# A change to a kernel

A Trainium2 kernel in Tile for eight cores. Each change is traced through the code before it is run; then its result is given, and at the end why.

## The reference

~~~python
import math
import jax, jax.numpy as jnp
from jax import lax
import numpy as np
D_MODEL = 2048
BATCH = 1
SEQ = 256
DEPTH = 2
N_A_LAYERS = DEPTH // 2
N_B_LAYERS = DEPTH - N_A_LAYERS
CONV_WIDTH = 31
HEAD_DIM = 128
N_HEADS = D_MODEL // HEAD_DIM
N_KV_HEADS = 4
GROUP = N_HEADS // N_KV_HEADS
WINDOWS = (128, 512, 2048)
DILATIONS = (1, 4, 16)
BLOCK = 128
PAD_UNIT = math.lcm(*DILATIONS) * BLOCK
ROPE_THETA = 500000.0
ROT_DIM = HEAD_DIM // 4
D_FF = 4 * D_MODEL
NORM_EPS = 1e-6
LN_EPS = 1e-5
kernel_name = "yoco_conformer_dilated_hybrid"
def rmsnorm(x, g):
    x32 = x.astype(jnp.float32)
    y = x32 * lax.rsqrt(jnp.mean(x32 * x32, axis=-1, keepdims=True) + NORM_EPS)
    return (y * g.astype(jnp.float32)).astype(x.dtype)
def layernorm(x, g, b):
    x32 = x.astype(jnp.float32)
    mu = jnp.mean(x32, axis=-1, keepdims=True)
    xc = x32 - mu
    var = jnp.mean(xc * xc, axis=-1, keepdims=True)
    y = xc * lax.rsqrt(var + LN_EPS) * g.astype(jnp.float32) + b.astype(jnp.float32)
    return y.astype(x.dtype)
def rope_tables(seq):
    pos = jnp.arange(seq, dtype=jnp.float32)
    inv = ROPE_THETA ** (-jnp.arange(0, ROT_DIM, 2, dtype=jnp.float32) / ROT_DIM)
    ang = pos[:, None] * inv[None, :]
    return jnp.cos(ang), jnp.sin(ang)
def partial_rope(x, cos, sin):
    half = ROT_DIM // 2
    shape = (1, x.shape[1]) + (1,) * (x.ndim - 3) + (half,)
    c = cos.reshape(shape).astype(x.dtype)
    s = sin.reshape(shape).astype(x.dtype)
    x1 = x[..., :half]
    x2 = x[..., half:ROT_DIM]
    return jnp.concatenate([x1 * c - x2 * s, x2 * c + x1 * s, x[..., ROT_DIM:]], axis=-1)
def conformer_conv(y, w_in, b_in, w_dw, b_dw, ln_g, ln_b, w_out, b_out):
    u = y @ w_in + b_in
    a, gate = jnp.split(u, 2, axis=-1)
    u = a * jax.nn.sigmoid(gate)
    u = lax.conv_general_dilated(
        u, w_dw[:, None, :], window_strides=(1,), padding=[(CONV_WIDTH - 1, 0)],
        dimension_numbers=("NWC", "WIO", "NWC"), feature_group_count=u.shape[-1]) + b_dw
    u = jax.nn.silu(layernorm(u, ln_g, ln_b))
    return u @ w_out + b_out
def sq_relu_mlp(y, w_in, w_out):
    h = jax.nn.relu(y @ w_in)
    return (h * h) @ w_out
def shared_kv(h, g, w_kv, cos, sin):
    B, S, _ = h.shape
    kv = rmsnorm(h, g) @ w_kv
    k, v = jnp.split(kv, 2, axis=-1)
    k = partial_rope(k.reshape(B, S, N_KV_HEADS, HEAD_DIM), cos, sin)
    v = v.reshape(B, S, N_KV_HEADS, HEAD_DIM)
    return k, v
def _with_prev_block(t):
    prev = jnp.pad(t[:, :-1], ((0, 0), (1, 0)) + ((0, 0),) * (t.ndim - 2))
    return jnp.concatenate([prev, t], axis=2)
def dilated_branch(q, k, v, dil, steps):
    B, Sp, KVH, G, hd = q.shape
    n = Sp // dil // BLOCK
    qb = q.reshape(B, n, BLOCK, dil, KVH, G, hd)
    kw = _with_prev_block(k.reshape(B, n, BLOCK, dil, KVH, hd))
    vw = _with_prev_block(v.reshape(B, n, BLOCK, dil, KVH, hd))
    s = jnp.einsum("bncrhgd,bnkrhd->bnrhgck", qb, kw,
                   preferred_element_type=jnp.float32) * (1.0 / math.sqrt(hd))
    c = jnp.arange(BLOCK)[:, None]
    j = jnp.arange(2 * BLOCK)[None, :]
    dist = c + BLOCK - j
    band = (dist >= 0) & (dist <= steps)
    first = (jnp.arange(n) == 0)[:, None, None]
    valid = band[None] & ~(first & (j < BLOCK)[None])
    s = jnp.where(valid[None, :, None, None, None], s, -jnp.inf)
    m = jnp.max(s, axis=-1, keepdims=True)
    p = jnp.exp(s - m)
    l = jnp.sum(p, axis=-1, keepdims=True)
    o = jnp.einsum("bnrhgck,bnkrhd->bncrhgd", p.astype(v.dtype), vw)
    l_t = jnp.transpose(l[..., 0], (0, 1, 5, 2, 3, 4))
    lse = jnp.transpose((m + jnp.log(l))[..., 0], (0, 1, 5, 2, 3, 4))
    o = o.astype(jnp.float32) / l_t[..., None]
    return o.reshape(B, Sp, KVH, G, hd), lse.reshape(B, Sp, KVH, G)
def dilated_mixture(q, k, v):
    S = q.shape[1]
    Sp = -(-S // PAD_UNIT) * PAD_UNIT
    pad = Sp - S
    q = jnp.pad(q, ((0, 0), (0, pad), (0, 0), (0, 0), (0, 0)))
    k = jnp.pad(k, ((0, 0), (0, pad), (0, 0), (0, 0)))
    v = jnp.pad(v, ((0, 0), (0, pad), (0, 0), (0, 0)))
    outs, lses = [], []
    for win, dil in zip(WINDOWS, DILATIONS):
        o, lse = dilated_branch(q, k, v, dil, win // dil)
        outs.append(o)
        lses.append(lse)
    w = jax.nn.softmax(jnp.stack(lses, axis=0), axis=0)
    o = jnp.einsum("ibshg,ibshgd->bshgd", w, jnp.stack(outs, axis=0))
    return o[:, :S].astype(q.dtype)
def dilated_attn_layer(y, k, v, w_q, w_o, cos, sin):
    B, S, _ = y.shape
    q = partial_rope((y @ w_q).reshape(B, S, N_KV_HEADS, GROUP, HEAD_DIM), cos, sin)
    o = dilated_mixture(q, k, v)
    return o.reshape(B, S, N_HEADS * HEAD_DIM) @ w_o
def setup_float32(seed: int = 0) -> dict:
    key = jax.random.key(0)
    ks = jax.random.split(key, 20)
    D = D_MODEL
    f32 = jnp.float32
    def nrm(k, shape, scale):
        return jax.random.normal(k, shape, f32) * scale
    return {
        "x": nrm(ks[0], (BATCH, SEQ, D), 1.0),
        "norm_mix": 1.0 + nrm(ks[1], (DEPTH, D), 0.01),
        "norm_mlp": 1.0 + nrm(ks[2], (DEPTH, D), 0.01),
        "conv_w_in": nrm(ks[3], (N_A_LAYERS, D, 2 * D), D ** -0.5),
        "conv_b_in": nrm(ks[4], (N_A_LAYERS, 2 * D), 0.02),
        "conv_w_dw": nrm(ks[5], (N_A_LAYERS, CONV_WIDTH, D), CONV_WIDTH ** -0.5),
        "conv_b_dw": nrm(ks[6], (N_A_LAYERS, D), 0.02),
        "conv_ln_g": 1.0 + nrm(ks[7], (N_A_LAYERS, D), 0.01),
        "conv_ln_b": nrm(ks[8], (N_A_LAYERS, D), 0.02),
        "conv_w_out": nrm(ks[9], (N_A_LAYERS, D, D), D ** -0.5),
        "conv_b_out": nrm(ks[10], (N_A_LAYERS, D), 0.02),
        "kv_norm": 1.0 + nrm(ks[11], (D,), 0.01),
        "w_kv": nrm(ks[12], (D, 2 * N_KV_HEADS * HEAD_DIM), D ** -0.5),
        "attn_w_q": nrm(ks[13], (N_B_LAYERS, D, N_HEADS * HEAD_DIM), D ** -0.5),
        "attn_w_o": nrm(ks[14], (N_B_LAYERS, N_HEADS * HEAD_DIM, D), (N_HEADS * HEAD_DIM) ** -0.5),
        "mlp_w_in": nrm(ks[15], (DEPTH, D, D_FF), D ** -0.5),
        "mlp_w_out": nrm(ks[16], (DEPTH, D_FF, D), D_FF ** -0.5),
        "final_norm": 1.0 + nrm(ks[17], (D,), 0.01),
    }
def reference_float32(x, norm_mix, norm_mlp, conv_w_in, conv_b_in, conv_w_dw, conv_b_dw,
              conv_ln_g, conv_ln_b, conv_w_out, conv_b_out, kv_norm, w_kv,
              attn_w_q, attn_w_o, mlp_w_in, mlp_w_out, final_norm):
    S = x.shape[1]
    cos, sin = rope_tables(S)
    h = x
    k_sh = None
    v_sh = None
    for layer in range(DEPTH):
        y = rmsnorm(h, norm_mix[layer])
        if layer < N_A_LAYERS:
            a = layer
            h = h + conformer_conv(y, conv_w_in[a], conv_b_in[a], conv_w_dw[a], conv_b_dw[a],
                                   conv_ln_g[a], conv_ln_b[a], conv_w_out[a], conv_b_out[a])
        else:
            j = layer - N_A_LAYERS
            h = h + dilated_attn_layer(y, k_sh, v_sh, attn_w_q[j], attn_w_o[j], cos, sin)
        h = h + sq_relu_mlp(rmsnorm(h, norm_mlp[layer]), mlp_w_in[layer], mlp_w_out[layer])
        if layer == N_A_LAYERS - 1:
            k_sh, v_sh = shared_kv(h, kv_norm, w_kv, cos, sin)
    return rmsnorm(h, final_norm)
_drawn_inputs = setup_float32
def setup_float32(seed=0):
    import zlib
    import numpy as np
    out = dict(_drawn_inputs(seed))
    spreads = {}
    factors = {'norm_mix': 8.0,
     'norm_mlp': 5.094,
     'conv_b_in': 4.06,
     'conv_ln_g': 7.894,
     'conv_ln_b': 4.591,
     'conv_b_out': 2.69,
     'kv_norm': 34.566,
     'final_norm': 32.13,
     'conv_b_dw': 4.216}
    for name, (base, spread) in spreads.items():
        noise = np.random.default_rng([zlib.crc32(name.encode()), seed]).standard_normal(out[name].shape)
        drawn = base * np.exp(spread * noise) if base else spread * noise
        out[name] = __import__('jax').numpy.asarray(drawn.astype(out[name].dtype))
    for name, factor in factors.items():
        out[name] = (out[name] * factor).astype(out[name].dtype)
    return out
def setup_inputs():
    return {k: jnp.asarray(v).astype(jnp.bfloat16) for k, v in setup_float32(0).items()}
def reference(**inputs):
    out = reference_float32(**{k: v.astype(jnp.float32) for k, v in inputs.items()})
    return jax.tree.map(lambda v: v.astype(jnp.bfloat16), out)
~~~

## The kernel

This version passes the check below. Parts that the changes do not touch are left out, as marked.

~~~python
import math
import numpy as np
import concourse.bass as bass
from concourse import mybir
BF = mybir.dt.bfloat16
F16 = mybir.dt.float16
F32 = mybir.dt.float32
I32 = mybir.dt.int32
ACT = mybir.ActivationFunctionType
OP = mybir.AluOpType
AX = mybir.AxisListType
ALL = ("core_a", "core_b", "hbm")
# ... lines 13 to 61 left out
def kernel(tc, ins, outs):
# ... lines 63 to 68 left out
    with ExitStack() as st:
# ... lines 70 to 78 left out
        def load(dst, src_):
            i = nc.sync.dma_start(out=dst, in_=src_)
# ... lines 81 to 86 left out
        early = mp.tile([128, 16384], BF, name="mw", tag="mw")
        xs = [early[:, 2048 * h: 2048 * h + 2048] for h in range(2)]
        xT = early[:, 4096:8192].bitcast(F16).rearrange("p (k t) -> p k t", k=16)
# ... lines 90 to 97 left out
        src = ins["conv_w_in"][0, :, :].rearrange("(k p) (two r c) -> p k two r c", p=128, two=2, r=8)
        for q in range(4):
            for two in (1, 0):
                load(wci[:, 4 * q: 4 * q + 4, two, :], src[:, 4 * q: 4 * q + 4, two, bass.ds(pid, 1), :])
# ... lines 102 to 132 left out
        blank = early[:, 12288:12800]
        nc.vector.memset(blank, 0.0)
        warm_bank = pt.tile([128, 512], F32, name="warm", tag="ptr")
        def warm(n, cols=512):
            for _ in range(n):
# ... lines 138 to 156 left out
        nc.gpsimd.dma_start(
            out=colsB[0:4, :],
            in_=ins["conv_b_in"][0, :].rearrange("(two r t p) -> r two t p", two=2, r=8, p=128)[bass.ds(pid, 1), :, :, :])
# ... lines 160 to 183 left out
        art = [[recv([128, 2, 8, 64], f"ar{h}{t}") for t in range(2)] for h in range(2)]
        ar = [[art[h][c // 2][:, c % 2, :, :] for c in range(4)] for h in range(2)]
        orr = [[art[h][t][:].rearrange("p c r f -> p (c r f)").rearrange("p (r a) -> p r a", r=8) for t in range(2)] for h in range(2)]
        sr = [[recv([128, 8, 4 if i == 0 else 3 if (h, i) == (1, 4) else 2], f"sr{h}_{i}", F32) for i in range(5)] for h in range(2)]
# ... lines 188 to 191 left out
        def allgather(dst, src_):
            s = cc.sems[nsem[0]]
            nsem[0] += 1
            inc = cc.remote_dma_broadcast_einops(dst, src_, remote_sem=s, repeat="R p a -> S p R a")
            cc.wait_inc(s, inc, acquire=[dst])
        def allgather2(dst, src_, dst2, src2):
            s = cc.sems[nsem[0]]
            nsem[0] += 1
            inc = cc.remote_dma_broadcast_einops(dst, src_, remote_sem=s, repeat="R p a -> S p R a")
            inc += cc.remote_dma_broadcast_einops(dst2, src2, remote_sem=s, repeat="R p a -> S p R a")
            cc.wait_inc(s, inc, acquire=[dst, dst2])
        def alltoall(dst, src_):
            s = cc.sems[nsem[0]]
            nsem[0] += 1
            inc = cc.remote_dma_broadcast_einops(dst, src_, remote_sem=s, rearrange="R p S f -> S p R f")
            cc.wait_inc(s, inc, acquire=[dst])
# ... lines 208 to 226 left out
        scale = [None, None]
        def set_scale(h, n16):
            s = cp.tile([128, 2], F32, name=f"scale{h}", tag=f"scale{h}", bufs=3)
            nc.vector.tensor_scalar(out=s[:, 0:1], in0=n16[:], scalar1=0.0625, scalar2=1.0, op0=OP.mult, op1=OP.min)
            nc.vector.reciprocal(out=s[:, 1:2], in_=s[:, 0:1])
            scale[h] = s
        def row_of(col):
            p = pt.tile([128, 128], F32, name="prow", tag="ptr")
            mm(p[:], col.broadcast_to([128, 128]), idf[:], True, True)
            r = kp.tile([128, 128], F32, name="rowb", bufs=3)
            nc.scalar.activation(out=r[:], in_=p[:], func=ACT.Copy)
            return r
        def cols_of(raw, n, name):
            p = pt.tile([128, n], BF, name="pcol", tag="ptr")
            nc.tensor.transpose(p[:], raw[:], idb[0:n, 0:n])
            c = cp.tile([128, n], F32, name=name)
            nc.vector.tensor_copy(out=c[:], in_=p[:])
            return c
        gx = cols_of(colsA, 16, "gx")
        dwc = cp.tile([128, 4, 16], BF, name="dwc")
        diag = wp.tile([128, 4, 16, 64], BF, name="diag", tag="diag")
        def diags(g, e):
            e.tensor_tensor(out=diag[:, g, :, :], in0=pair[:].unsqueeze(1).broadcast_to([128, 16, 64]),
                            in1=dwc[:, g, :].unsqueeze(2).broadcast_to([128, 16, 64]), op=OP.mult)
        def transpose_x(h, k):
            p = pt.tile([128, 4, 128], BF, name="ptx", tag="ptr")
            for j in range(4):
                nc.tensor.transpose(p[:, j, :], xs[h][:, 128 * (k + j): 128 * (k + j) + 128], idb[:])
            return lambda whole=False: evacuate_x(h, k, p, whole)
        def evacuate_x(h, k, p, whole=False):
            if whole:
                nc.vector.tensor_tensor(out=xT[:, k: k + 4, 128 * h: 128 * h + 128], in0=p[:],
                                        in1=gx[:, k: k + 4].unsqueeze(2).broadcast_to([128, 4, 128]), op=OP.mult)
                return
            for j in range(4):
                dst, col = xT[:, k + j, 128 * h: 128 * h + 128], gx[:, k + j: k + j + 1]
                if k % 8:
                    nc.scalar.activation(out=dst, in_=p[:, j, :], func=ACT.Copy, scale=col)
                else:
                    nc.vector.tensor_scalar(out=dst, in0=p[:, j, :], scalar1=col, scalar2=None, op0=OP.mult)
# ... lines 267 to 276 stand in the diff
            nc.vector.scalar_tensor_tensor(out=w[:], in0=ssx[:, 0:1], scalar=-1.0, in1=ssx[:, 1:2], op0=OP.mult, op1=OP.subtract)
            yield
            nc.vector.tensor_scalar(out=w[:], in0=w[:], scalar1=EPS, scalar2=None, op0=OP.subtract)
            yield
            y = kp.tile([128, 1], F32, name="nwt")
            t = kp.tile([128, 1], F32, name="nwt2")
            nc.vector.tensor_scalar(out=y[:].bitcast(I32), in0=w[:].bitcast(I32), scalar1=-0.5,
                                    scalar2=float(0x5F3759DF - 2 ** 30), op0=OP.mult, op1=OP.add)
            yield
            for c in (3.0, 12.0):
                nc.vector.scalar_tensor_tensor(out=t[:], in0=w[:], scalar=y[:], in1=y[:], op0=OP.mult, op1=OP.mult)
                yield
                nc.vector.scalar_tensor_tensor(out=y[:], in0=t[:], scalar=c, in1=y[:], op0=OP.add, op1=OP.mult)
                yield
            rxs[h] = kp.tile([128, 1], F32, name="ratio")
            nc.vector.tensor_scalar(out=rxs[h][:], in0=y[:], scalar1=0.0625, scalar2=None, op0=OP.mult)
            yield
            set_scale(h, y)
            yield
        KORD = list(range(0, 16, 2)) + list(range(1, 16, 2))
        SC = 1.0 / math.sqrt(128.0)
        kvT = cp.tile([128, 2, 2, 128], F16, name="kvT")
        vv = cp.tile([128, 2, 128], F16, name="vv")
        def ktile(buf, k):
            return buf[k % 2][:, k // 2, :]
        def glu(h, t, pa, pg, row):
            g = kp.tile([128, 128], F32, name="gl", tag="gl", bufs=6)
            nc.vector.tensor_tensor(out=g[:], in0=pg, in1=row[:], op=OP.mult)
            nc.scalar.activation(out=g[:], in_=g[:], func=ACT.Sigmoid, bias=cb[:, 2 + t: 3 + t])
            a = kp.tile([128, 128], F32, name="al", tag="gl", bufs=6)
            nc.vector.tensor_tensor(out=a[:], in0=pa, in1=row[:], op=OP.mult)
            def fin():
                for q in range(2):
                    own, far = slice(64 * q, 64 * q + 64), slice(64 - 64 * q, 128 - 64 * q)
                    s0 = 32 + 128 * h
                    nc.vector.scalar_tensor_tensor(out=u[own, 2 * t + q, s0 - q: s0 - q + 128], in0=a[own, :], scalar=cb[own, t: t + 1],
                                                   in1=g[own, :], op0=OP.add, op1=OP.mult)
                    nc.scalar.activation(out=u[far, 2 * t + q, s0 - 1 + q: s0 + 127 + q], in_=u[own, 2 * t + q, s0 - q: s0 - q + 128],
                                         func=ACT.Copy)
            return fin
        def norm_scale(h, t):
            y = kp.tile([128, 128], F16, name="y16", bufs=3)
            nc.vector.tensor_scalar(out=y[:], in0=res[h][:, 128 * t: 128 * t + 128], scalar1=scale[h][:, 0:1], scalar2=None, op0=OP.mult)
            return y
        def norm_pay(y, t, gain):
            q = pt.tile([128, 128], F16, name="ptr", tag="ptr")
            nc.tensor.transpose(q[:], y[:], idh[:])
            pay = kp.tile([128, 128], F16, name="pay", tag="pay", bufs=4)
            if gain is None:
                nc.vector.tensor_copy(out=pay[:], in_=q[:])
            else:
                nc.vector.tensor_scalar(out=pay[:], in0=q[:], scalar1=gain[:, t: t + 1], scalar2=None, op0=OP.mult)
            return pay
        def square_sum(h, t, ss):
            sq = kp.tile([128, 128], F32, name="sq", tag="gl", bufs=6)
            nc.scalar.activation(out=sq[:], in_=res[h][:, 128 * t: 128 * t + 128], func=ACT.Square, accum_out=ss[:, t: t + 1])
        def norm_ratio(h, i, between=None, first=None):
            tot = kp.tile([128, 1], F32, name="tot")
            nc.vector.tensor_reduce(out=tot[:], in_=sr[h][i][:, :, 0:2], axis=AX.XY, op=OP.add)
            n16 = rms16(tot[:], between)
            rc = kp.tile([128, 1], F32, name="ratio")
            nc.vector.tensor_scalar(out=rc[:], in0=n16[:], scalar1=scale[h][:, 1:2], scalar2=0.0625, op0=OP.mult, op1=OP.mult)
            first and first(rc)
            set_scale(h, n16)
            return rc
        def bank():
# ... lines 343 to 349 stand in the diff
                for _ in x_rstd_steps(0, ssx):
                    pass
                rx = rxs[0]
                yield
                pu = [bank() for _ in range(4)]
                for q in range(3):
                    for m in (2, 3, 0, 1):
                        for k in range(4 * q, 4 * q + 4):
                            mm(pu[m][:, 0:128], wci[:, k, m // 2, 128 * (m % 2): 128 * (m % 2) + 128], xT[:, k, 0:128], k == 0, False)
                yield
                fins = []
                for t in range(2):
                    for m in (2 + t, t):
                        for k in range(12, 16):
                            mm(pu[m][:, 0:128], wci[:, k, m // 2, 128 * t: 128 * t + 128], xT[:, k, 0:128], False, k == 15)
                    if t == 0:
                        row = row_of(rx[:])
                    fins.append(glu(0, t, pu[t][:, 0:128], pu[2 + t][:, 0:128], row))
                for k in (0, 4, 8):
# ... lines 369 to 388 stand in the diff
                    ps.append(p)
                for _ in rx_steps[1]:
                    pass
                row = row_of(rxs[1][:])
                fins = [glu(1, t, ps[t][:, 0:128], ps[t][:, 128:256], row) for t in range(2)]
                for fin in fins:
                    fin()
            yield
            ps = [bank() for _ in range(2)]
            ss = kp.tile([128, 4], F32, name="ss4")
            for t in range(2):
                o = ps[t][:, 0:128]
                mm(o, ones[:], brow[:, 0, 128 * t: 128 * t + 128], True, False)
                for q in range(2):
                    for n in range(16):
                        s0 = 128 * h + 2 * n + 2
                        mm(o[:, 64 * q: 64 * q + 64], u[:, 2 * t + q, s0: s0 + 128], diag[:, 2 * t + q, n, :], False, q == 1 and n == 15)
                    yield
# ... lines 407 to 419 stand in the diff
            w = kp.tile([128, 1], F32, name="rstd")
            nc.vector.scalar_tensor_tensor(out=w[:], in0=tot[:, 0:1], scalar=tot[:, 0:1], in1=tot[:, 1:2], op0=OP.mult, op1=OP.subtract)
            nc.vector.tensor_scalar(out=w[:], in0=w[:], scalar1=0.0, scalar2=LN_EPS * 2048.0 * 2048.0, op0=OP.min, op1=OP.subtract)
            mu = kp.tile([128, 1], F32, name="mu")
            nc.vector.tensor_scalar(out=mu[:], in0=tot[:, 0:1], scalar1=1.0 / 2048, scalar2=None, op0=OP.mult)
            r = inv_sqrt(w, other)
            nmr = kp.tile([128, 1], F32, name="nmr")
            nc.vector.scalar_tensor_tensor(out=nmr[:], in0=mu[:], scalar=-1.0, in1=r[:], op0=OP.mult, op1=OP.mult)
            zs = [kp.tile([128, 128], F16, name="z", tag="z", bufs=4) for _ in range(2)]
            nc.vector.tensor_scalar(out=zs[0][:], in0=ps[0][:, 0:128], scalar1=mu[:], scalar2=r[:], op0=OP.subtract, op1=OP.mult)
            nc.scalar.activation(out=zs[1][:], in_=ps[1][:, 0:128], func=ACT.Identity, scale=r[:], bias=nmr[:])
            yield
            vs = []
            for t in range(2):
                q = pt.tile([128, 128], F16, name="ptr", tag="ptr")
                nc.tensor.transpose(q[:], zs[t][:], idh[:])
                v = kp.tile([128, 128], F32, name="al", tag="gl", bufs=6)
                if t:
                    nc.scalar.activation(out=v[:], in_=q[:], func=ACT.Identity, scale=lng[:, 1:2], bias=cb[:, 7:8])
                else:
                    nc.vector.tensor_scalar(out=v[:], in0=q[:], scalar1=lng[:, 0:1], scalar2=cb[:, 6:7], op0=OP.mult, op1=OP.add)
                sv = kp.tile([128, 128], F32, name="gl", tag="gl", bufs=6)
                vs.append((v, sv))
            for v, sv in vs:
                nc.scalar.activation(out=sv[:], in_=v[:], func=ACT.Sigmoid)
            for t in range(2):
                pay = kp.tile([128, 128], F16, name="pay", tag="pay", bufs=4)
                nc.vector.tensor_tensor(out=pay[:], in0=vs[t][0][:], in1=vs[t][1][:], op=OP.mult)
                allgather(yr[0][h][t][:], pay[:])
            yield
            yield from proj_norm(h, 1, yr[0][h], wco, brow[:, 1, :], xown[:, h, :], cb[:, 8:10], yr[1][h])
        def proj_norm(h, i, buf, w, bias_row, old, gain, dst):
            p = bank()
            if bias_row is not None:
                mm(p[:, 0:256], ones[:], bias_row, True, False)
            for n, k in enumerate(KORD):
                if n == 8 and bias_row is None:
                    yield "oa"
                mm(p[:, 0:256], ktile(buf, k), w[:, k, :], n == 0 and bias_row is None, n == 15)
            ss = kp.tile([128, 2], F32, name="ss2")
            for t in range(2):
                cs = slice(128 * t, 128 * t + 128)
                nc.vector.tensor_tensor(out=res[h][:, cs], in0=p[:, cs], in1=old[:, cs], op=OP.add)
            ys = [norm_scale(h, t) for t in range(2)]
            for t in range(2):
                square_sum(h, t, ss)
            yield "ob"
            pays = [norm_pay(ys[t], t, gain) for t in range(2)]
            allgather(dst[0][:], pays[0][:])
            allgather2(dst[1][:], pays[1][:], sr[h][i][:], ss[:])
            yield "pay"
        ratios = {}
        def mlp(h, i, win, wout, buf, last):
            hid = kp.tile([128, 8, 128], F16, name="hid")
            def relu_square(g, p):
                rl = kp.tile([128, 4, 128], F32, name="rl", tag="f2k", bufs=2)
# ... lines 476 to 482 stand in the diff
                    pbs.append(bank()[:].rearrange("p (m t) -> p m t", m=4))
                for n, k in enumerate(KORD):
                    if n == 8:
                        yield f"f{f}a"
                    mm(pbs[-1][:, f % 4, :], win[:, k, 128 * f: 128 * f + 128], ktile(buf, k), n == 0, n == 15)
                if f == ratio_at:
                    ratios[h] = norm_ratio(h, i)
                if f == row_at:
                    row = row_of(ratios[h][:])
# ... lines 492 to 499 stand in the diff
                return wout[:, k, :].rearrange("p (s c) -> p s c", s=8)[:, s0: s1, 64 * c: 64 * c + 64]
            def reduce(c):
                red = kp.tile([128, 64], F32, name="red")
                nc.vector.tensor_reduce(out=red[:], in_=ar[h][c].rearrange("p r c -> p c r"), axis=AX.X, op=OP.add)
                rs = res[h][:, 64 * c: 64 * c + 64]
                nc.vector.tensor_tensor(out=rs, in0=rs, in1=red[:], op=OP.add)
            def while_sending(t):
                if h == 0:
                    some_q(4 if t == 0 else 1)
            def send(t):
                if last:
                    cs = slice(128 * t, 128 * t + 128)
                    f = kp.tile([128, 128], BF, name="fin", bufs=4)
                    nc.vector.tensor_tensor(out=f[:], in0=res[h][:, cs], in1=gfin[:, cs], op=OP.mult)
                    square_sum(h, t, ss)
                    if t:
                        allgather(sr[h][4][:], ss[:])
                    allgather(yr[0][h][t][:].bitcast(BF), f[:])
                else:
                    y = norm_scale(h, t)
                    while_sending(t)
                    pay = norm_pay(y, t, None)
                    square_sum(h, t, ss)
                    if t:
# ... lines 524 to 572 stand in the diff
                nc.vector.tensor_tensor(out=f[:, 0:64], in0=res[h][:, cs], in1=gfin[:, cs], op=OP.mult)
                sq = kp.tile([128, 128], F32, name="sq", tag="gl", bufs=6)
                nc.scalar.activation(out=sq[:, 0:64], in_=res[h][:, cs], func=ACT.Square, accum_out=ss[:, 1:2])
                allgather(yr[0][h][1][:, :, 0:64].bitcast(BF), f[:, 0:64])
                cs = slice(192, 256)
                banks = [bank() for _ in range(2)]
                for b in banks:
                    mm(b[:, 0:64], idf[:], res[h][:, cs], True, False)
                for b in banks:
                    for r in range(8):
                        mm(b[:, 0:64], idh[:], ar[h][3][:, r, :], False, r == 7)
                nc.scalar.activation(out=sq[:, 64:128], in_=banks[0][:, 0:64], func=ACT.Square, accum_out=ss[:, 2:3])
                nc.vector.tensor_tensor(out=f[:, 64:128], in0=banks[1][:, 0:64], in1=gfin[:, cs], op=OP.mult)
                allgather(sr[h][4][:], ss[:])
                allgather(yr[0][h][1][:, :, 64:128].bitcast(BF), f[:, 64:128])
            else:
                reduce(3)
                send(1)
            yield "s1"
        def attn(h):
            def rotation(dst, src_, tab, n):
                def table(a, b):
                    return tab[:, 64 * h + a: 64 * h + b].unsqueeze(1).broadcast_to([128, n, b - a])
                ta = kp.tile([128, 2, 32], F32, name="ta")
                tb = kp.tile([128, 2, 32], F32, name="tb")
                yield nc.vector.tensor_tensor(out=ta[:, 0:n, :], in0=src_[:, :, 0:32], in1=table(0, 32), op=OP.mult)
                yield nc.vector.tensor_tensor(out=tb[:, 0:n, 0:16], in0=src_[:, :, 16:32], in1=table(32, 48), op=OP.mult)
                yield nc.vector.tensor_tensor(out=tb[:, 0:n, 16:32], in0=src_[:, :, 0:16], in1=table(48, 64), op=OP.mult)
                yield nc.vector.tensor_tensor(out=dst[:, :, 0:32], in0=ta[:, 0:n, :], in1=tb[:, 0:n, :], op=OP.add)
            pkv = pt.tile([128, 1, 128], F32, name="pkv", tag="ptr")
            p = bank()
            def kv_mm(ns):
                for n in ns:
                    mm(pkv[:, 0, :], ktile(yr[0][h], KORD[n]), wqkv[:, KORD[n], 256:384], n == 0, n == 15)
            def q_mm(ns):
                for n in ns:
                    mm(p[:, 0:256], ktile(yr[0][h], KORD[n]), wqkv[:, KORD[n], 0:256], n == 0, n == 15)
            kv_mm(range(8))
            yield "kva"
            q_mm(range(8))
            yield "qa"
            kv_mm(range(8, 16))
            kr = kp.tile([128, 1, 128], F32, name="kr", tag="gl", bufs=6)
            nc.scalar.activation(out=kr[:, :, 32:128], in_=pkv[:, :, 32:128], func=ACT.Copy)
            turn = rotation(kr, pkv, rope_kv, 1)
            count = [0]
            def between():
                count[0] += 1
                if count[0] > 4:
                    next(turn, None)
            kq = kp.tile([128, 1, 128], F16, name="kq", tag="z", bufs=4)
            def scaled_kq(rc):
                for _ in turn:
# ... lines 626 to 639 left out
            psb = bank()
# ... lines 641 to 646 left out
            nc.scalar.activation(out=qf[:], in_=pv[:, :, 0:32], func=ACT.Copy, scale=rc[:])
            qk = kp.tile([128, 2, 128], F16, name="qk")
            nc.scalar.activation(out=qk[:, :, 32:128], in_=pv[:, :, 32:128], func=ACT.Copy, scale=rc[:])
            for _ in rotation(qk, qf, rope, 2):
# ... lines 651 to 657 left out
            nc.vector.tensor_copy(out=kvT[:, h, :, :].unsqueeze(2),
                                  in_=yr[1][h][0][:].rearrange("p (two g) d -> p two g d", two=2)[:, :, bass.ds(pid // 2, 1), :])
# ... lines 660 to 664 left out
            nc.scalar.activation(out=vv[:, h, :], in_=pvt[:], func=ACT.Copy)
# ... lines 666 to 671 left out
            for j in range(2):
                nc.scalar.activation(out=pe[:, j, 0:nk], in_=ps[:, j, 0:nk], func=ACT.Exp, scale=SC, bias=nm[:, j: j + 1],
# ... lines 674 to 678 left out
            for j in range(2):
# ... lines 680 to 682 left out
                if j:
                    nc.scalar.activation(out=pT[j][:, 0: h + 1, :], in_=pp[:, 0: h + 1, :], func=ACT.Copy)
# ... lines 685 to 687 left out
            for j in range(2):
# ... lines 689 to 692 left out
                if j:
                    nc.scalar.activation(out=pay[:], in_=o[:], func=ACT.Copy)
# ... lines 695 to 698 left out
            yield from proj_norm(h, 3, orr[h], wo, None, res[h], cb[:, 10:12], yr[1][h])
        def finish(h):
            tot = kp.tile([128, 1], F32, name="tot")
            nc.vector.tensor_reduce(out=tot[:], in_=sr[h][4][:], axis=AX.XY, op=OP.add)
            rc = kp.tile([128, 1], F32, name="ratio")
            nc.scalar.activation(out=rc[:], in_=tot[:], func=ACT.Sqrt, scale=1.0 / 2048, bias=eps[:])
            nc.vector.reciprocal(out=rc[:], in_=rc[:])
            ob = kp.tile([128, 8, 2, 128], BF, name="ob", tag="part")
            for i, (t, r0, r1) in enumerate(((0, 5, 8), (0, 0, 2), (1, 0, 2), (0, 2, 5), (1, 2, 5), (1, 5, 8))):
                rs = slice(r0, r1)
                dst, src_ = ob[:, rs, t, :], yr[0][h][t][:, rs, :].bitcast(BF)
                if i == 0:
                    nc.scalar.activation(out=dst, in_=src_, func=ACT.Copy, scale=rc[:])
                else:
                    nc.vector.tensor_scalar(out=dst, in0=src_, scalar1=rc[:], scalar2=None, op0=OP.mult)
            for r0, r1, eng in ((0, 2, nc.sync), (2, 5, nc.sync), (5, 8, nc.scalar)):
                eng.dma_start(out=out[0, 128 * h: 128 * h + 128, 256 * r0: 256 * r1],
                              in_=ob[:, r0: r1, :, :].rearrange("p r t c -> p (r t c)"))
        def run(gens, order):
            for ch in order:
                next(gens[int(ch)], None)
        def go(gen, name):
            for got in gen:
                if got == name:
                    return
            raise ValueError(name)
        conv_gen = [conv(0), conv(1)]
        run(conv_gen, "0")
        pdw = pt.tile([128, 4, 16], BF, name="pdw", tag="ptr")
        for g in range(4):
            nc.tensor.transpose(pdw[:, g, :], dwr[:, g, :, :].rearrange("n s c -> n (s c)"), idb[0:16, 0:16])
        nc.vector.tensor_copy(out=dwc[:], in_=pdw[:])
        diags(0, nc.vector)
        for g in range(1, 4):
            diags(g, nc.gpsimd)
        run(conv_gen, "00")
        cb = cols_of(colsB, 16, "cb")
        lng = cp.tile([128, 2], F32, name="lng")
        nc.vector.tensor_scalar(out=lng[:], in0=cb[:, 4:6], scalar1=128.0, scalar2=None, op0=OP.mult)
        run(conv_gen, "0")
        run(conv_gen, "0001")
# ... lines 740 to 763 stand in the diff
        load_cols(wo, ins["attn_w_o"][0, :, :])
        wide[0] = False
        win1 = load_in(1)
        wout1 = load_out(1)
        gfin = cp.tile([128, 256], BF, name="gfin")
        load(gfin[:], ins["final_norm"][:].rearrange("(o c) -> o c", o=1).broadcast_to([128, 256]))
        cq = cols_of(colsC, 32, "cq")
        wqkv = wp.tile([128, 16, 384], F16, name="wqkv", tag="wci")
        def scale_kv(ks):
            for k in ks:
                nc.scalar.activation(out=wqkv[:, k, 256:384], in_=wraw[:, k, 256:384], func=ACT.Copy, scale=cq[:, 16 + k: 17 + k])
        unscaled = list(range(16))
        def some_q(n=1):
            for k in unscaled[:n]:
                nc.vector.tensor_scalar(out=wqkv[:, k, 0:256], in0=wraw[:, k, 0:256], scalar1=cq[:, k: k + 1], scalar2=None, op0=OP.mult)
            del unscaled[:n]
        go(mA, "c03")
# ... lines 781 to 787 stand in the diff
        scale_kv(range(8, 12))
# ... lines 789 to 804 stand in the diff
        go(mB, "c12")
# ... lines 806 to 812 stand in the diff
        go(nA, "f2")
        go(mB, "s1")
        ratios[0] = norm_ratio(0, 3)
        go(b, "q")
        go(nA, "f3a")
        go(b, "k")
        go(nA, "f3")
        go(b, "m")
        go(nA, "f4")
        go(b, "qT")
        go(nA, "f5")
        go(b, "s")
        go(nA, "f7")
        go(b, "p")
        go(nA, "c00")
        go(b, "o")
        go(nA, "c21")
        go(b, "ob")
        go(nA, "c02")
        go(b, "pay")
        go(nA, "s0")
        go(nB, "f2")
        nc.scalar.preload_act_table(ACT.Sqrt)
        go(nA, "s1")
        go(nB, "f4")
        finish(0)
        go(nB, "s1")
        finish(1)
~~~

## The check

Each version is built for the chip and then run in the instruction-level simulator with its race detector on. The run must end, and the outputs must be finite and agree with the reference within bounds. A version can fail by a data race, a semaphore race, a deadlock, NaN or inf, wrong values, a read of memory that it has not written, or a refusal by the build. The simulator fills memory that was never written with NaN and refuses most reads of bytes that still belong to an earlier tile. Tile gives a tile its slot at its first write; tiles of one tag take their slots in the order in which the code first writes them, while other ready work may be reordered; a deadlock over slots is found when the kernel is built.

## Change 1, to the kernel above

~~~diff
--- before.py
+++ after.py
@@ -267,10 +267,12 @@
         def x_square(h):
             ssx = kp.tile([128, 2], F32, name="ssx")
             for c in range(2):
+                if c and h:
+                    yield ssx
                 sqx = early[:, 8192 + 2048 * h + 1024 * c: 9216 + 2048 * h + 1024 * c]
                 nc.scalar.activation(out=sqx, in_=xs[h][:, 1024 * c: 1024 * c + 1024], func=ACT.Square,
                                      scale=1.0 / math.sqrt(2048.0), accum_out=ssx[:, c: c + 1])
-            return ssx
+            yield ssx
         rx_steps, rxs, early_x = {}, {}, []
         def x_rstd_steps(h, ssx):
             w = kp.tile([128, 1], F32, name="rstd")
@@ -343,7 +345,7 @@
             return pm.tile([128, 512], F32, name="pmm", tag="pmm")
         def conv(h):
             if h == 0:
-                ssx = x_square(0)
+                ssx = next(x_square(0))
                 for k in range(0, 16, 4):
                     transpose_x(0, k)()
                 yield
@@ -369,20 +371,24 @@
                     early_x.append(transpose_x(1, k))
                 for fin in fins:
                     fin()
-                early_x[0](True)
-                early_x[1]()
-                early_x[2](True)
+                for ev in early_x:
+                    ev(True)
+                squares = x_square(1)
+                next(squares)
             else:
                 early_x.append(transpose_x(1, 12))
                 yield
                 early_x[3](True)
-                rx_steps[1] = x_rstd_steps(1, x_square(1))
+                for _ in range(4):
+                    next(rx_steps[1])
                 yield
                 ps = []
                 for t in range(2):
                     p = bank()
                     for two in (1, 0):
                         for k in range(16):
+                            if k == 8 and t and not two:
+                                yield
                             mm(p[:, 128 * two: 128 * two + 128], wci[:, k, two, 128 * t: 128 * t + 128], xT[:, k, 128:256], k == 0, k == 15)
                         if two == 0 or t:
                             yield
@@ -407,13 +413,13 @@
                 nc.vector.tensor_reduce(out=ss[:, t: t + 1], in_=o, axis=AX.X, op=OP.add)
                 sq = kp.tile([128, 128], F32, name="sq", tag="gl", bufs=6)
                 nc.scalar.activation(out=sq[:], in_=o, func=ACT.Square, scale=math.sqrt(2048.0), accum_out=ss[:, 2 + t: 3 + t])
+                if t == 0 and h == 0:
+                    rx_steps[1] = x_rstd_steps(1, next(squares))
                 if t:
                     allgather(sr[h][0][:], ss[:])
                     yield
-            later = [0]
             def other():
-                later[0] += 1
-                if h == 0 and later[0] > 2:
+                if h == 0:
                     next(rx_steps[1], None)
             tot = kp.tile([128, 2], F32, name="tot2")
             nc.vector.tensor_reduce(out=tot[:], in_=sr[h][0][:].rearrange("p r (j t) -> p j r t", j=2), axis=AX.XY, op=OP.add)
@@ -476,7 +482,7 @@
                 nc.vector.scalar_tensor_tensor(out=rl[:], in0=p, scalar=0.0, in1=row[:].unsqueeze(1).broadcast_to([128, 4, 128]),
                                                op0=OP.max, op1=OP.mult)
                 nc.scalar.activation(out=hid[:, 4 * g: 4 * g + 4, :], in_=rl[:], func=ACT.Square, scale=0.25)
-            ratio_at, row_at, relu_at = (None, 4, 5) if h != last else (3, 5, 5)
+            ratio_at, row_at, relu_at = (None, 4, 6 if h else 5) if h != last else (3, 5, 5)
             pbs = []
             for f in range(8):
                 if f % 4 == 0:
@@ -492,8 +498,8 @@
                 if f == relu_at:
                     relu_square(0, pbs[0])
                 yield f"f{f}"
-            relu_square(1, pbs[1])
-            yield "r"
+            if last or not h:
+                relu_square(1, pbs[1])
             part = kp.tile([128, 4, 8, 64], F16, name="part", tag="part")
             ss = kp.tile([128, 3], F32, name="ss3") if last and h else kp.tile([128, 2], F32, name="ss2")
             def wk(k, c, s0, s1):
@@ -524,49 +530,53 @@
                         allgather2(yr[0][h][1][:], pay[:], sr[h][2][:], ss[:])
                     else:
                         allgather(yr[0][h][0][:], pay[:])
-            early_k = 3 if h == 0 else 0
             outb = [None] * 5
-            def out_mm(c, ks):
-                for k in ks:
+            def out_mm(c, q):
+                for k in range(2 * q, 2 * q + 2):
                     if k == 0:
-                        outb[c] = bank()[:, 0: 512 if c < 3 else 256].rearrange("p (s c) -> p s c", c=64)
-                    w = wk(k, c, 0, 8) if c < 3 else wk(k, 3, 4 * (c - 3), 4 * (c - 3) + 4)
+                        outb[c] = bank()[:, 0: 256 if c == 4 or (last and c == 3) else 512].rearrange("p (s c) -> p s c", c=64)
+                    if last and c >= 3:
+                        w = wk(k, 3, 4 * (c - 3), 4 * (c - 3) + 4)
+                    else:
+                        w = wk(k, c, 0, 8)
                     mm(outb[c], hid[:, k, :], w, k == 0, k == 7)
-            for c in range(early_k):
-                for q in range(2):
-                    out_mm(c, range(2 * q, 2 * q + 2))
-                    yield f"c{c}{q}"
-            for c in range(3):
-                for q in range(2 if c < early_k else 0, 4):
-                    out_mm(c, range(2 * q, 2 * q + 2))
-                    if q < 3:
-                        yield f"c{c}{q}"
-                p = outb[c]
-                nc.scalar.activation(out=part[:, c, :, :], in_=p, func=ACT.Copy, scale=16.0)
+            def exchange(c):
+                nc.scalar.activation(out=part[:, c, :, :], in_=outb[c], func=ACT.Copy, scale=16.0)
                 alltoall(ar[h][c], part[:, c, :, :])
                 if c:
                     reduce(c - 1)
-                yield f"c{c}3"
-            for half in range(2):
-                out_mm(3 + half, range(4))
-                yield f"h{half}a"
-                out_mm(3 + half, range(4, 8))
-                p = outb[3 + half]
-                dst = part[:, 3, 4 * half: 4 * half + 4, :]
-                if half:
-                    nc.scalar.activation(out=dst, in_=p, func=ACT.Copy, scale=16.0)
-                    alltoall(ar[h][3], part[:, 3, :, :])
-                    if not last:
-                        yield "h1"
-                    send(0)
-                    reduce(2)
-                    yield "s0"
-                else:
-                    if last:
+            if last:
+                early = [(c, q) for c in range(3) for q in range(2)] if h == 0 else []
+                order = early + [(c, q) for c in range(3) for q in range(4) if (c, q) not in early]
+            elif h == 0:
+                order = [(c, q) for c in range(3) for q in range(2)] + [(3, 0), (3, 1)] + [(c, q) for q in (2, 3) for c in range(4)]
+            else:
+                order = [(c, q) for c in range(4) for q in range(4)]
+            for c, q in order:
+                out_mm(c, q)
+                if q == 3:
+                    exchange(c)
+                yield f"c{c}{q}"
+                if (h, last, c, q) == (1, False, 0, 1):
+                    relu_square(1, pbs[1])
+                    yield "r"
+            if last:
+                for half in range(2):
+                    for q in range(4):
+                        out_mm(3 + half, q)
+                        if q == 1:
+                            yield f"h{half}a"
+                    p = outb[3 + half]
+                    dst = part[:, 3, 4 * half: 4 * half + 4, :]
+                    if half:
+                        nc.scalar.activation(out=dst, in_=p, func=ACT.Copy, scale=16.0)
+                        alltoall(ar[h][3], part[:, 3, :, :])
+                    else:
                         nc.vector.tensor_scalar(out=dst, in0=p, scalar1=16.0, scalar2=None, op0=OP.mult)
-                    else:
-                        nc.scalar.activation(out=dst, in_=p, func=ACT.Copy, scale=16.0)
-                    yield "h0"
+                        yield "h0"
+            send(0)
+            reduce(2)
+            yield "s0"
             if last and h:
                 cs = slice(128, 192)
                 f = kp.tile([128, 128], BF, name="fin", bufs=4)
@@ -740,24 +750,25 @@
         for h in range(2):
             nc.gpsimd.tensor_copy(out=xown[:, h, :], in_=xs[h].rearrange("p (r c) -> p r c", r=8)[:, bass.ds(pid, 1), :].rearrange("p r c -> p (r c)"))
         run(conv_gen, "00")
-        run(conv_gen, "11" + "1" + "00" )
+        run(conv_gen, "1111" + "00" + "1")
         colsC = cp.tile([32, 128], BF, name="colsC")
         nc.gpsimd.dma_start(out=colsC[0:16, :], in_=rows(ins["norm_mix"][1, :], 16))
         nc.gpsimd.dma_start(out=colsC[16:32, :], in_=rows(ins["kv_norm"][:], 16))
-        run(conv_gen, "1101011")
+        run(conv_gen, "1" + "11" + "0" + "11" + "0" + "1")
         wraw = wp.tile([128, 16, 384], BF, name="wraw", tag="diag")
-        run(conv_gen, "111")
+        run(conv_gen, "1")
         for k in range(0, 16, 4):
             for j in (k, k + 2):
                 load(wraw[:, j: j + 2, 256:384], ins["w_kv"][128 * j: 128 * j + 256, :].rearrange("(k p) c -> p k c", p=128))
             for j in (k, k + 2):
                 load(wraw[:, j: j + 2, 0:256], ins["attn_w_q"][0, 128 * j: 128 * j + 256, :].rearrange("(k p) c -> p k c", p=128))
         mA, mB = [mlp(h, 1, win0, wout0, yr[1][h], False) for h in range(2)]
-        go(mA, "f4")
+        go(mA, "f2")
         run(conv_gen, "1")
-        go(mA, "c11")
+        go(mA, "f6")
         run(conv_gen, "1")
-        go(mA, "c21")
+        go(mA, "f7")
+        go(mA, "c00")
         run(conv_gen, "1")
         nc.scalar.preload_act_table(ACT.Exp)
         wo = wp.tile([128, 16, 256], BF, name="wo", tag="wco")
@@ -781,7 +792,7 @@
         scale_kv(range(0, 4))
         todo = iter([some_q] * 4 + [lambda: go(mA, "c13")])
         ratios[1] = norm_ratio(1, 1, lambda: next(todo, lambda: None)())
-        go(mA, "h1")
+        go(mA, "c33")
         scale_kv(range(4, 8))
         go(mB, "f2")
         go(mA, "s0")
@@ -789,16 +800,16 @@
         go(mB, "f4")
         go(mA, "s1")
         scale_kv(range(12, 16))
-        go(mB, "f5")
+        go(mB, "f6")
         some_q(16)
-        go(mB, "f6")
+        go(mB, "f7")
         a, b = attn(0), attn(1)
         go(a, "k")
-        go(mB, "f7")
+        go(mB, "c00")
         go(a, "m")
-        go(mB, "c00")
+        go(mB, "r")
         go(a, "qT")
-        go(mB, "c01")
+        go(mB, "c02")
         go(a, "s")
         go(mB, "c11")
         go(a, "p")
@@ -806,7 +817,7 @@
         go(a, "o")
         go(mB, "c23")
         go(a, "ob")
-        go(mB, "h0")
+        go(mB, "c31")
         go(a, "pay")
         go(mB, "s0")
         nA, nB = [mlp(h, 3, win1, wout1, yr[1][h], True) for h in range(2)]
~~~

### Trace

1. The hunks in order.
 - `x_square` becomes a generator; for h=1 it pauses between its two Square instructions. Touches `ssx` and `early[:, 10240:12288]`.
 - `conv(0)` uses `next(x_square(0))`, evacuates three transposes with `ev(True)`, and starts `squares`.
 - `conv(1)` takes four steps of `rx_steps[1]`; one extra yield inside its last projection loop.
 - `rx_steps[1]` is now created after t=0 of the depthwise part of `conv(0)`; `other` loses its counter.
 - `mlp`: `relu_at` is 6 for h=1 of layer 0; `relu_square(1)` moves for that case; label "r" now exists only there.
 - `mlp` output: new `out_mm(c, q)`, `exchange(c)` and `order`; non-last chunk 3 becomes one 512-wide bank; the halves remain for `last`; `send(0)` and `reduce(2)` move behind the block. Touches tag `pmm`, `part`, `ar[h][c]`, `res[h]`.
 - The schedule strings and `go` labels are rewritten.

2. Is `ssx` complete before `x_rstd_steps(1, ...)` reads it? For h=0, `if c and h` is false, so a single `next` runs both Squares. For h=1 the first `next` (end of the glu part of `conv(0)`) writes column 0. The second, `next(squares)`, runs c=1, writes column 1 and yields `ssx`. Both columns are written before the first step reads `ssx[:, 1:2]`. The scratch ends at 12288, where `blank` starts, so there is no overlap.

3. Does every name exist when a generator resumes? Stops of `conv(0)`: 1 transposes, 2 rstd, 3 q loops, 4 glu, 5-8 depthwise, 9 allgather, 10 z, 11 payloads, 12 "ob", 13 "pay". Before the changed strings, "0", "00", "0" and "0001" leave it at stop 7, past t=0, so `rx_steps[1]` exists. `conv(1)` is at stop 1.
 - "00" brings `conv(0)` to 9. "1111" takes `conv(1)` to 5, the new mid-loop stop, and its four `next(rx_steps[1])` find the generator.
 - "00" reaches 10 and 11, and "1" completes the projection at 6.
 - "1","11","0","11","0","1" gives `conv(1)` 7, 8, 9; `conv(0)` 12; `conv(1)` 10, 11; `conv(0)` 13; `conv(1)` 12.
 - The later "1" gives 13; three single "1"s give 14, 15, 16. All 16 stops are used.
 `scale[1]` is set at stop 7 at the latest by `for _ in rx_steps[1]`, before `norm_scale` at 15. Closed.

4. Could the earlier start of `rx_steps[1]` run out of slots of "rstd", "nwt" or "nwt2"? It holds one tile of each from stop 2 of `conv(1)`, and stop 10 of `conv(0)` writes its own "rstd". `inv_sqrt` is left out, so whether it uses "nwt" cannot be read. Previously `other` also interleaved these tiles with those of `inv_sqrt`, so the number of overlapping chains remains two. No slot shortage is shown.

5. Does `wraw` (tag "diag") overwrite a live `diag`? The last depthwise matmul of `conv(1)` is before its stop 11, and the first `load(wraw...)` is after stop 13. `wo` (tag "wco") is loaded after stop 16, and `wco` is last read before stop 15. Closed.

6. How many `pmm` banks does the new order need? For h=0, layer 0, it is (0,0),(0,1),(1,0),(1,1),(2,0),(2,1),(3,0),(3,1), then q=2 for c=0..3, then q=3 for c=0..3. Four `outb` banks are live after (3,0). `pu = [bank() for _ in range(4)]` holds four at once, so the pool has at least four. `relu_square(1, pbs[1])` precedes the first `out_mm` for h=0, freeing that bank; the proj bank of `conv(1)` is last read at stop 15, before (0,0). Four suffice there. For mB, `pbs[1]`, `outb[0]`, attention's `p` and `psb` may meet: four again, as far as the printed lines show.

7. Do the four interleaved accumulations disturb each other? The Trainium skill's PSUM page says the first matmul clears written-bits over its own 2 KiB bank only. Each `outb[c]` has its own bank, with `k == 0` as the start flag. Width: c=3 non-last is 512 columns and `wk(k, 3, 0, 8)` gives 8 × 64 = 512. Shapes agree.

8. Is `hid` written before use? For mB, q=0 and q=1 read k=0..3, filled by `relu_square(0)` at f6. After (0,1) the tuple `(1, False, 0, 1)` matches, `relu_square(1)` fills k=4..7, and "r" follows; (0,2) reads k=4 only then. For h=0 and for `last`, the second half is filled before the loop. Closed.

9. Do the labels exist in order? mA: f2, f6, f7, c00, c03, c13, c33, s0, s1; c13 follows c03 in q=3. mB: f2, f4, f6, f7, c00, r, c02, c11, c12, c23, c31, s0, s1. nA: c00, c21, c02, s0, where c02 comes after the six early pairs. None is skipped.

10. Is each chunk reduced exactly once? `reduce(c)` executes `nc.vector.tensor_tensor(out=rs, in0=rs, in1=red[:], op=OP.add)`, an in-place addition into `res[h][:, 64*c : 64*c+64]`. The callers in a non-last `mlp`:
 - `exchange(0)`: `if c:` is false, no reduction.
 - `exchange(1)`: `reduce(0)`, columns 0-63.
 - `exchange(2)`: `reduce(1)`, columns 64-127.
 - `exchange(3)`: `reduce(2)`, columns 128-191.
 - after the loop: `send(0)`, then `reduce(2)` again, columns 128-191.
 - the final else: `reduce(3)`, columns 192-255.
 Earlier, chunk 3 was sent by the half code without `reduce(c - 1)`, so the single `reduce(2)` after `send(0)` was the only one. Now `order` contains (3,3) for both h=0 and h=1 when `last` is false, and `exchange(3)` carries the reduction too.

11. Could the second call be harmless? `ar[h][2]` still holds the same received sums: the next `alltoall` into it belongs to layer 1. So `res` gets twice the MLP output in 64 of each core's 256 columns, a quarter of the model's columns, for all 256 rows. `send(1)` then normalises those columns, the squares enter `ss`, and `res` is the residual of layer 1. By the reference, `norm_mlp` is about 5.1, so relu-squared values are around tens and the MLP output is far larger than x of scale 1. A doubled term is not a rounding effect. Nothing makes it non-finite, since it is only a factor of two.

12. Is the `last` path also affected? There `order` covers c in range(3), so `exchange` reduces chunks 0 and 1 and the trailing `reduce(2)` occurs once. The h=1 tail handles chunk 3 by its own matmuls with `idf` and `idh`. That path is right; the fault is confined to layer 0.

13. Ranking. Slot and bank counts that depend on left-out lines are possible concerns, but no line shows a shortage. The second `reduce(2)` in mA and mB is certain on every schedule. It is ordered by ordinary tile dependencies, so no race or hang follows. The forecast is a run that ends with finite outputs that miss the reference, from the doubled chunk 2 of the first layer's MLP.

Verdict before the run: it gives wrong values (chance of passing: 3 in 100).

### Result

The version gave wrong values.

~~~text
AssertionError: relative error 6.776631e-01 > 2e-2
assert 0.6776630952084954 < 0.02
~~~

## Trying a fix

Step 10 already finds this fault, and the relative error 6.776631e-01 against the bound 2e-2 fits its second `reduce(2)` in `mA` and `mB`. The repair keeps the call after `send(0)`, which `last` also needs, and bars chunk 3 from reducing in `exchange`.

~~~diff
--- before.py
+++ after.py
@@ -544,5 +544,5 @@
                 nc.scalar.activation(out=part[:, c, :, :], in_=outb[c], func=ACT.Copy, scale=16.0)
                 alltoall(ar[h][c], part[:, c, :, :])
-                if c:
+                if 0 < c < 3:
                     reduce(c - 1)
             if last:
~~~

With `0 < c < 3`, `exchange` reduces chunks 0 and 1, the call after `send(0)` reduces chunk 2 and the final branch chunk 3, each once. `send(0)` reads only columns 0 to 127, complete by then. The `last` path is unchanged. No tile or semaphore is added. The remaining risk is a smaller numeric fault hidden under the large error; the printed shapes, labels and accumulation starts show none. Chance of passing: 93 in 100.

The patched version passed the check.

The run confirms that the doubled `reduce(2)` was the whole failure; the patched version was not run on a chip. The patch cures the fault: one condition changes, no order is added, and the single 512-wide bank for chunk 3 and the new `order` stay. Nothing of the change is given up. Another place to mend is the shared tail, where `reduce(2)` could run under `if last:`, leaving layer 0's chunk 2 to `exchange(3)`; that variant was not run.

## Why change 1 failed

`reduce` adds in place, so in layer 0 each received chunk must be added to `res[h]` exactly once; the rule comes from the code. Before the change, chunk 3 went out from the half code, which called no `reduce(c - 1)`. A chip would be harmed too: by the code both additions are ordinary ordered instructions, so the doubled sum does not depend on the simulator.

The trace in hindsight. Step 10 decided it by listing the callers of `reduce`; step 11 showed that `ar[h][2]` still holds the same received partial sums.

Step 6's "Four suffice there" holds for mA: `conv(1)` takes its projection bank and reads it for the last time between its stops 14 and 15, before `go(mA, "c00")`. After that label only its payload transposes, in tag `ptr`, their evacuation and its sends remain.

Steps 4 and 6 rested on left-out lines, `inv_sqrt` and the size of `pmm`; the patched version's pass settles for the build and simulator that neither slots nor banks run short.

To carry over. When a special-cased last chunk is folded into a shared helper that also accumulates in place, list every caller of the accumulation per chunk, tail included, and check that each chunk is added once.
